# A change to a kernel

A Trainium2 kernel in raw Bass. Each change is traced through the code before it is run; then its result is given, and at the end why.

## The inputs

From the reference program:

~~~python
D_MODEL = 1024
BATCH = 1
SEQ = 256
DEPTH = 1
GRID_W = 64
CTX_LEN = 256
NORM_EPS = 1e-6
N_MOD = 6
NA_HEADS = 16
NA_HEAD_DIM = 64
NA_WIDTH = NA_HEADS * NA_HEAD_DIM
NA_KH = 8
NA_KW = 16
ROPE_BASE = 10000.0
SSD_WIDTH = 2 * D_MODEL
SSD_HEAD_DIM = 64
SSD_HEADS = SSD_WIDTH // SSD_HEAD_DIM
SSD_GROUPS = 4
SSD_STATE = 128
SSD_CONV = 5
SSD_CHUNK = 128
SSD_XBC = SSD_WIDTH + 2 * SSD_GROUPS * SSD_STATE
N_EXPERTS = 16
EXPERT_FF = 2048
EC_CAPACITY_FACTOR = 2
IN_COLS = 3 * NA_WIDTH + SSD_WIDTH + SSD_XBC + 2 * SSD_HEADS + 2 * D_MODEL
DEPTH_2 = 2
HEAD_DIM = 64
A_HEADS = 4
A_VDIM = 2 * HEAD_DIM
B_HEADS = 8
B_BRANCHES = ((128, 1), (512, 4), (2048, 16))
B_BLOCK = 128
C_HEADS = 16
C_Q_RANK = 384
C_KV_RANK = 256
C_NOPE = 64
C_ROPE = 32
C_VDIM = 64
C_SCALE = (C_NOPE + C_ROPE) ** -0.5
IDX_HEADS = 8
IDX_DIM = 64
IDX_ROPE = 32
TOPK_MAX = 256
Q_BLOCK = 128
D_FF = 4 * D_MODEL
PLE_DIM = 256
ROPE_THETA = 10000.0
EPS = 1e-6
N_EVEN = (DEPTH_2 + 1) // 2
F32 = jnp.float32
def setup_inputs(seed=0):
    out = dict(first_inputs(seed))
    for name, value in second_inputs(seed + 1).items():
        if name != "x":
            out[name + "_2"] = value
    return out
def setup_inputs(seed=0):
    import zlib
    import numpy as np
    out = dict(_drawn_inputs(seed))
    spreads = {}
    factors = {'norm_post_ffn': 3.268,
     'na_rpb': 7.136,
     'ssd_d_skip': 4.442,
     'g_cq_2': 2.743,
     'g_ckv_2': 5.435}
    for name, (base, spread) in spreads.items():
        noise = np.random.default_rng([zlib.crc32(name.encode()), seed]).standard_normal(out[name].shape)
        drawn = base * np.exp(spread * noise) if base else spread * noise
        out[name] = jnp.asarray(drawn.astype(out[name].dtype))
    for name, factor in factors.items():
        out[name] = (out[name] * factor).astype(out[name].dtype)
    return out
~~~

## The kernel

This version passes the check below. Parts that the changes do not touch are left out, as marked.

~~~python
from contextlib import ExitStack
import numpy as np
import concourse.bass as bass
from concourse import mybir
F32 = mybir.dt.float32
F32R = mybir.dt.float32r
ALU = mybir.AluOpType
ACT = mybir.ActivationFunctionType
AX = mybir.AxisListType
P = 128
L = 256
TT = L // P
D = 1024
KT = D // P
EPS = 1e-6
NEG = -1e30
HD = 64
# ... lines 18 to 20 left out
NA_HEADS, GRID_W, NA_KH, NA_KW = 16, 64, 8, 16
SSD_W, SSD_HEADS, SSD_G, SSD_N, CONV = 2048, 32, 4, 128, 5
GB = SSD_W // SSD_G // P
GH = SSD_HEADS // SSD_G
NE, FF, CAP = 16, 2048, 32
A_HEADS, B_HEADS = 4, 8
C_HEADS, CQ, CKV, CROPE, CNOPE = 16, 384, 256, 32, 64
# ... lines 28 to 30 left out
SKIP0 = 4 * SSD_HEADS + 4 * HD
# ... lines 32 to 50 left out
    one = lambda m: m.astype(f)
# ... lines 52 to 81 left out
    cc, ss = angles(tok, 16)
# ... lines 83 to 90 left out
    masks = np.stack([np.concatenate([m[:P, :P], m[P:, :]], 1) for m in (cmask, wmask)], 1).astype(f)
# ... lines 92 to 121 left out
    dr = r[None, :] - r[:, None] + NA_KH - 1
    dc = np.clip(w[None, :] - w[:, None] + NA_KW - 1, 0, 2 * NA_KW - 2)
    bias = np.where(ok[None], a["na_rpb"][0][:, dr, dc], f(NEG)).astype(f)
# ... lines 125 to 145 left out
def build(nc, d, out):
    es = ExitStack()
    with es:
        def sb(name, shape, dt=F32):
            return es.enter_context(nc.sbuf_tensor(name, shape, dt))
        def sem(name):
            return es.enter_context(nc.semaphore(name))
# ... lines 153 to 168 left out
        masks = sb("masks", [P, 2, 3 * P])
        pcol = sb("pcol", [P, NPCOL])
        heads = sb("heads", [P, SKIP0 + SSD_HEADS])
        router = sb("router", [P, KT, NE])
        mod = sb("mod", [P, 48])
# ... lines 174 to 180 left out
        epsc = sb("epsc", [P, 1])
        bank = [es.enter_context(nc.psum_tensor(f"bank{i}", [P, 512], F32)) for i in range(8)]
        def cm(name):
            i = CST.index(name) * P
            return cst[:, i:i + P]
# ... lines 186 to 190 left out
        ident, ones = cm("ident"), cm("ones")
# ... lines 192 to 195 left out
            def take(self, *dims):
                n = int(np.prod(dims))
                v = work[:, self.at:self.at + n]
                self.at += n
                assert self.at <= self.end, self.at
                if len(dims) == 1:
                    return v
                names = "abcde"[:len(dims)]
                return v.rearrange(f"p ({' '.join(names)}) -> p {' '.join(names)}", **dict(zip(names, dims)))
        consts_in = sem("consts_in")
        tables_in = sem("tables_in")
# ... lines 207 to 211 left out
        gemm_ready, gemm_freed = sem("gemm_ready"), sem("gemm_freed")
# ... lines 213 to 229 left out
            def link(ins):
                counts[id(s)] = counts.get(id(s), 0) + 1
                ins.then_inc(s, 1)
                eng.wait_ge(s, counts[id(s)])
# ... lines 234 to 241 left out
        GROUP, groups = {}, 0
# ... lines 243 to 251 left out
        SPLIT = []
        def chunk(name, src, kt, n, released=None, split=False):
# ... lines 254 to 348 left out
        hi_made, lo_made = sem("hi_made"), sem("lo_made")
# ... lines 350 to 357 left out
        def split_lower(dve, name):
            lo, hi = halves_of(name, ring_parts)
            dve.wait_ge(hi_made, SPLIT.index(name) + 1)
            dve.tensor_tensor(lo, halves_of(name, ring)[0], hi, ALU.subtract).then_inc(lo_made, 1)
        PIECE = 512
        def split_lower_pool(pool, name):
            lo, hi = halves_of(name, ring_parts)
            whole = halves_of(name, ring)[0]
            _, kt, n, _ = chunks[CHUNK[name]]
            pool.wait_ge(hi_made, SPLIT.index(name) + 1)
            for c in range(0, kt * n, PIECE):
                ins = pool.tensor_tensor(lo[:, c:c + PIECE], whole[:, c:c + PIECE], hi[:, c:c + PIECE], ALU.subtract)
            ins.then_inc(lo_made, 1)
        def split_after(split, eng, name):
            later = NAME_OF.get(CHUNK[name] + 3)
            if later in SPLIT:
                split(eng, later)
# ... lines 375 to 390 left out
        def feat_groups(pe, name, blocks, rows, t0, t1, first, n_groups):
            for i in range(n_groups):
                n, block = first + i, blocks + i
                w = split_chunk(pe, name if name in CHUNK else f"{name}_{block // 2}")
                c = block % 2 * P
                if n >= 4:
                    pe.wait_ge(gemm_freed, n - 3)
                for k in range(KT):
                    last = product3(pe, bank[n % 4][:, 0:t1 - t0], [x[:, k, c:c + P] for x in w], [x[:, k, t0:t1] for x in rows],
                                    k == 0, k == KT - 1)
                last.then_inc(gemm_ready, 1)
# ... lines 402 to 583 left out
        hT = hT_hi, hT_lo
# ... lines 585 to 588 left out
        cc = r1.take(KT, 2)
# ... lines 590 to 672 left out
            def turn(i):
                def some(pe):
                    if i == 0:
                        pe.wait_ge(gemm_freed, GROUP["ada11"] + 1)
                    last = ada_turn(pe, range(i, i + 2), ada_more, bank[7])
                    if i + 2 == n:
                        last.then_inc(ada_cols, 1)
                return some
# ... lines 681 to 760 left out
        def att_pe(pe, A, scores, value, between={}):
# ... lines 762 to 782 left out
        def att_dve(dve, A, after, lam_of=None, between={}):
# ... lines 784 to 838 left out
        def head_values(A, v, PT, heads, causal, first, store):
            def value(pe, u):
# ... lines 841 to 843 left out
                blk, side = h // 2, h % 2
# ... lines 845 to 867 left out
        AFTER_O = r2.at
# ... lines 869 to 936 left out
        def na_bias_pool(pool, hf, first, last):
# ... lines 938 to 940 left out
            for h in range(8 * hf + first, 8 * hf + last):
# ... lines 942 to 944 left out
        def na_scores_of(hf):
            def scores(pe, u, b):
                h, qt = u // 2, u % 2
                return pe.matmul(b[:, :], qz[:, h // 2, h % 2, qt * P:(qt + 1) * P], kT[:, h // 2, :], start=True, stop=True)
            return scores
        r3 = Region(AFTER_O)
# ... lines 951 to 957 stand in the diff
        GATES_AT = r3.at
        cin = r3.take(2, 2, L + 4)
        cacc = r3.take(3, 2, L)
        conv = r3.take(5, 2, L)
        convC = r3.take(L)
        bst = r3.take(TT, P)
        xdt = r3.take(2, TT, GB * P)
        xw = r3.take(2, TT, GB * P)
# ... lines 966 to 974 stand in the diff
        free = xw.rearrange("p d t n -> p (d t n)")
        av = free[:, 0:256].rearrange("p (t h) -> p t h", t=4)
# ... lines 977 to 979 left out
        sums = nc.dram_tensor("sums", (2, SSD_HEADS, L), F32).ap()
        TILES_OF = (((0, 0, 2, 0), (1, 2, 3, P)), ((0, 3, 4, 0), (1, 4, 6, 0)))
        (dt_abs, dt_exp, dt_one, dt_ln, dt_ready, acs_ready, acs_done, at_ready, wct_done, at_done, negA_done, ctxw_done,
         sums_out) = (sem(n) for n in (
# ... lines 984 to 994 stand in the diff
            return conv[:, b] if b < 5 else convC.unsqueeze(1)
        def x_block(pe, g, b):
            name, i, t1 = ((f"xs{g}", b, 2 * L), (f"b{g}", 0, 2 * L), (f"c{g}", 0, L))[max(0, b - GB + 1)]
            feat_groups(pe, name, i, hT, 0, t1, GROUP[f"xs{g}"] + b, 1)
        def dt_product(pe):
            w, n = split_chunk(pe, "dt"), GROUP["dt"]
            if n >= 4:
                pe.wait_ge(gemm_freed, n - 3)
            for i in range(4):
                for k in range(KT):
                    last = product3(pe, bank[n % 4][:, 64 * i:64 * i + 64], [x[:, k, i * P:(i + 1) * P] for x in hT], [x[:, k, :] for x in w],
                                    k == 0, k == KT - 1)
            last.then_inc(gemm_ready, 1)
        def dt_sums(pe):
# ... lines 1009 to 1014 left out
            le, ge, gt, lt = cm("le"), cm("ge"), cm("gt"), cm("lt")
# ... lines 1016 to 1023 left out
        def dt_turn(pe):
            pe.wait_ge(acs_done, 1)
            for t in range(TT):
                last = pe.transpose(bank[5][:, t * P:(t + 1) * P], acs[:, t, :], ident)
            last.then_inc(at_ready, 1)
# ... lines 1029 to 1034 left out
        def sums_act(act):
            act.wait_ge(acs_ready, 1)
            act.wait_ge(acs_done, 1)
            b = bank[4]
            act.activation(eacs, b[:, 0:128].rearrange("p (t h) -> p t h", t=TT), ACT.Exp).then_inc(ctxw_done, 1)
            act.activation(wctx, b[:, 128:256].rearrange("p (t h) -> p t h", t=TT), ACT.Exp).then_inc(ctxw_done, 1)
        def dt_dve(dve):
# ... lines 1042 to 1046 left out
            ps = bank[n % 4][:, 0:256].rearrange("p (t h) -> p t h", t=4)
            dve.tensor_tensor(x, ps, heads[:, 64:128].unsqueeze(1).broadcast_to([P, 4, 64]), ALU.add).then_inc(gemm_freed, 1)
# ... lines 1049 to 1051 left out
            dve.tensor_scalar(u, e, 1.0, None, ALU.add).then_inc(dt_one, 1)
# ... lines 1053 to 1060 left out
            link(dve.tensor_tensor(na, na, t, ALU.add))
            link(dve.scalar_tensor_tensor(dtv, x, 0.0, na, ALU.max, ALU.add))
            dve.wait_ge(negA_done, 1)
            dve.scalar_tensor_tensor(av, dtv, -1.0, nega.unsqueeze(1).broadcast_to([P, 4, 64]), ALU.mult, ALU.mult).then_inc(dt_ready, 1)
        def sums_dve(dve):
# ... lines 1066 to 1189 stand in the diff
                        pe.wait_ge(cb_done, g + 1)
                    for t in range(TT):
# ... lines 1192 to 1210 stand in the diff
                act.wait_ge(gemm_ready, n + 1)
                act.wait_ge(pad_zero, 1)
                if m >= 2:
                    act.wait_ge(conv_done, m - 1)
                s = 2 if b < 5 else 1
                act.copy(cin[:, m % 2, 0:s, 2:L + 2], bank[n % 4][:, 0:s * L].rearrange("p (s l) -> p s l", s=s)).then_inc(gemm_freed, 1)
            def silu(g, b):
# ... lines 1218 to 1233 stand in the diff
                act.activation(rstd, squares_bank(g)[:, 0:L], ACT.Sqrt, bias=epsc[:, :], scale=1.0 / (GB * P)).then_inc(y_std, 1)
            def take_gate(i):
                n = GROUP["gates"] + i
                act.wait_ge(gemm_ready, n + 1)
                act.copy(gT[:, i, :], bank[n % 4][:, 0:L]).then_inc(gemm_freed, 1)
                if i % 2 and i + 1 < EARLY_GATES:
# ... lines 1240 to 1295 stand in the diff
                if m >= 3:
                    dve.wait_ge(conv_silu, m - 2)
                s = 2 if b < 5 else 1
                c, x = cacc[:, m % 3, 0:s], cin[:, m % 2, 0:s]
                link(dve.tensor_scalar(c, x[:, :, 0:L], pc("conv_w", m * CONV), pc("conv_b", m), ALU.mult, ALU.add))
                for k in range(1, CONV):
                    ins = dve.scalar_tensor_tensor(c, x[:, :, k:k + L], pc("conv_w", m * CONV + k), c, ALU.mult, ALU.add)
                    if k < CONV - 1:
                        link(ins)
# ... lines 1305 to 1311 stand in the diff
            def spread(v):
                return v.unsqueeze(2).broadcast_to([P, GH, HD])
            def normalise(g):
                dve.wait_ge(y_std, g + 1)
# ... lines 1316 to 1396 stand in the diff
        gT = r4.take(16, L)
        UT_AT = r4.at
# ... lines 1399 to 1402 left out
        merged = sem("merged")
        o_rounded, o_made, y_rounded, y_made = sem("o_rounded"), sem("o_made"), sem("y_rounded"), sem("y_made")
# ... lines 1405 to 1415 left out
            feat_groups(pe, "gates", EARLY_GATES, hT, 0, L, GROUP["gates"] + EARLY_GATES, 16 - EARLY_GATES)
# ... lines 1417 to 1951 left out
        def ab_att_act(act):
# ... lines 1953 to 1957 left out
            act.activation(sub[:, 1, :], sub[:, 0, :], ACT.Sqrt, bias=epsc[:, :], scale=1.0 / P).then_inc(sub_std, 1)
            att_act(act, AB, AB.hooks[2])
            split_early_act(act, 0)
# ... lines 1961 to 1966 stand in the diff
            att_dve(dve, AA, after_a, lam_of=(lam[:, 5:6], first_map))
            dve.wait_ge(av_stored, 8)
            link(dve.tensor_tensor(oA2, oA, oA, ALU.mult))
            dve.tensor_reduce(sub[:, 0, :], oA2, AX.X, ALU.add).then_inc(sub_sum, 1)
            def scale_a(dve):
                dve.wait_ge(sub_std, 1)
                link(dve.reciprocal(sub[:, 2, :], sub[:, 1, :]))
# ... lines 1974 to 2014 left out
        def c_pe(pe):
# ... lines 2016 to 2053 left out
            def scores(pe, u, b):
                h, qt = u // 2, u % 2
                return pe.matmul(b[:, 0:causal_w(u)], q_c[:, h, qt * P:(qt + 1) * P], k_c[:, h, 0:causal_w(u)], start=True, stop=True)
# ... lines 2057 to 2060 left out
        def c_act(act):
            link = stepper(act, act_step)
            junk = acc.rearrange("p t l -> p (t l)")
            for i in range(4):
# ... lines 2065 to 2069 left out
                if c == 0:
# ... lines 2071 to 2073 left out
                    for j, n in enumerate((CQ, CKV)):
                        act.activation(stc[:, 4 + 2 * j + t:5 + 2 * j + t], stc[:, 2 * j + t:2 * j + t + 1], ACT.Sqrt, bias=epsc[:, :],
                                       scale=1.0 / n).then_inc(c_std, 1)
# ... lines 2077 to 2105 left out
        def c_dve(dve):
            link = stepper(dve, dve_step)
            def turned_block(i):
                b = bank[6 + i % 2]
                dve.wait_ge(ct_ready, i + 1)
                if 2 <= i < 5:
                    ins = dve.tensor_scalar(cqT[:, i - 2, :], b[:, 0:L], pc("cq", i - 2), None, ALU.mult)
                elif i >= 5:
                    ins = dve.tensor_scalar(ckvT[:, i - 5, :], b[:, 0:L], pc("ckv", i - 5), None, ALU.mult)
                elif i == 0:
                    for odd in range(2):
                        p = slice(64 - 64 * odd, 128 - 64 * odd)
                        ins = dve.tensor_copy(k_c[p, odd:C_HEADS:2, :], b[p, 0:L].unsqueeze(1).broadcast_to([64, C_HEADS // 2, L]))
                        if not odd:
                            link(ins)
                else:
                    ins = dve.tensor_copy(kiT, b[:, 0:L])
# ... lines 2123 to 2125 left out
            for t in range(TT):
                x = cct[:, t, r0:r0 + 64]
                xs = x.rearrange("p (g h j) -> p g h j", g=2, h=2)
# ... lines 2129 to 2156 left out
            for qt in range(TT):
                w = causal_w(qt)
                a, m = acc[:, qt, 0:w], mask_of(0, qt)
                for h in range(IDX_HEADS):
                    n = IDX_HEADS * qt + h
                    dve.wait_ge(ix_relu, n + 1)
                    dve.scalar_tensor_tensor(a, relu[:, n % 2, 0:w], wi[:, qt, h:h + 1], m if h == 0 else a, ALU.mult, ALU.add).then_inc(ix_added, 1)
                    dve.wait_ge(ix_added, n + 1)
            for qt in range(TT):
# ... lines 2166 to 2171 left out
                link(dve.tensor_tensor(bsel[:, qt, 0:w], a, m, ALU.add))
            dve.sem_inc(sel_done, 1)
            att_dve(dve, AC, AC.hooks[1])
# ... lines 2175 to 2181 stand in the diff
            sp.dma_start(cc, d["cc"]).then_inc(consts_in, 16)
            sp.dma_start(cst[:, :], d["cst"]).then_inc(consts_in, 16)
            sp.dma_start(pcol[:, :], d["pcol"]).then_inc(consts_in, 16)
            def load(c):
                src, kt, n, _ = chunks[c]
                if c >= SLOTS and chunks[c - SLOTS] is not None:
                    sp.wait_ge(*chunks[c - SLOTS][3])
                dst = ring[:, c % SLOTS, 0:kt * n].rearrange("p (t n) -> p t n", t=kt)
                sp.dma_start(dst, src).then_inc(slot_full[c % SLOTS], 16)
            for c in range(FE):
                if c == ADA_FIRST:
# ... lines 2193 to 2199 stand in the diff
                for w, rows, n in (("w_egate", 2 * P, FF), ("w_eup", 2 * P, FF), ("w_edown", 4 * P, D)):
                    for c in range(4):
# ... lines 2202 to 2208 left out
            def load_expert(e, first):
                for k, (src, kt) in enumerate(expert_sources(e)):
                    if k < 4:
                        sp.wait_ge(*(chunks[FE - SLOTS + k][3] if first else expert_left(8 + k, e - 1)))
                    else:
                        sp.wait_ge(*expert_left(k - 4, e))
                    s = (FE + k) % SLOTS
                    sp.dma_start(ring[:, s, :].rearrange("p (t n) -> p t n", t=kt), src).then_inc(slot_full[s], 16)
# ... lines 2217 to 2219 left out
            for c in range(FE + 12 * NE, len(chunks)):
                if c < FE + 12 * NE + SLOTS:
                    sp.wait_ge(*expert_left(8 + c - FE - 12 * NE, NE - 1))
                load(c)
            sp.wait_ge(x_done, 4 * 8)
# ... lines 2225 to 2227 left out
        def _(pe):
# ... lines 2229 to 2259 left out
        def _(act):
# ... lines 2261 to 2295 left out
        def _(dve):
# ... lines 2297 to 2328 left out
        def _(pool):
            ada_pool(pool)
            end_stage(pool, "pool")
            for hf in range(2):
                if hf == 0:
                    split_after(split_lower_pool, pool, "ada2")
# ... lines 2335 to 2337 left out
                for name in next_splits(hf):
                    split_lower_pool(pool, name)
                end_stage(pool, "pool")
            ssd_pool(pool)
# ... lines 2342 to 2347 stand in the diff
                if l == 0:
                    split_lower_pool(pool, "aq_0")
                    end_stage(pool, "pool")
                    split_lower_pool(pool, "aq_1")
# ... lines 2352 to 2376 left out
~~~

## The check

Each version is built for the chip and then run in the instruction-level simulator with its race detector on. The run must end, and the outputs must be finite and agree with the reference within bounds. A version can fail by a data race, a semaphore race, a deadlock, NaN or inf, wrong values, a read of memory that it has not written, or a refusal by the build. The simulator fills memory that was never written with NaN and refuses most reads of bytes that still belong to an earlier tile. The race detector takes semaphore waits and drains, with what follows from them, as order. Queue order serves between TensorE's matmuls and transposes, except in the row-tile case below; on another engine it does not order a compute instruction's write after an earlier compute instruction's read, whatever the distance. It also counts as data races, when nothing orders them, two engines on one PSUM bank and 32-partition quadrant, reads included; two matmuls from different row tiles of one tiling mode into one bank and quadrant; and two Pool instructions in which different Q7 cores both read or both write the same 16 partitions, the cores being counted from each operand's start partition. A wait on an engine's compute instruction covers its earlier compute instructions. Most reads of SBUF or PSUM bytes last written under another tensor's name are refused, padding included.

## Change 1, to the kernel above

~~~diff
--- before.py
+++ after.py
@@ -951,7 +951,7 @@
         yT = r3.take(16, L)
         AFTER_Y = r3.at
         dtv = r3.take(4, 64)
-        nacs = r3.take(TT, 64)
+        acs_at = r3.take(TT, 64)
         eacs = r3.take(TT, 64)
         wctx = r3.take(TT, 64)
         zs = r3.take(GB, L)
@@ -966,9 +966,11 @@
         h0 = r3.take(2, GB * P)
         yoff = r3.take(TT, GB * P)
         yo2 = r3.take(GB * P)
-        EMS = 3
+        EMS = 4
         cbm = r3.take(6, P)
-        Em = r3.take(EMS, 6, P)
+        Em = r3.take(EMS - 1, 6, P)
+        def decays(n):
+            return Em[:, n % EMS] if n % EMS < EMS - 1 else masks[:, :, :].rearrange("p m (c l) -> p (m c) l", l=P)
         abc = r3.take(2, 2, L)
         ysq, rstd = r3.take(2, L), r3.take(L)
         sp = xdt.rearrange("p d t n -> p (d t n)")[:, 0:6 * 256].rearrange("p (i t h) -> p i t h", i=6, t=4)
@@ -984,11 +986,11 @@
             "dt_abs", "dt_exp", "dt_one", "dt_ln", "dt_ready", "acs_ready", "acs_done", "at_ready", "wct_done", "at_done",
             "negA_done", "ctxw_done", "sums_out"))
         (pad_zero, conv_done, conv_silu, xt_ready, xt_done, xw_done, h0_ready, h0_done, yoff_ready, yoff_done, cb_ready,
-         cb_done, seg_added, seg_exp, seg_done, y_ready, y_gated, y_sq, y_tot, y_std, y_norm) = (sem(n) for n in (
+         cb_done, seg_lowered, seg_exp, seg_done, y_ready, y_gated, y_sq, y_tot, y_std, y_norm) = (sem(n) for n in (
              "pad_zero", "conv_done", "conv_silu", "xt_ready", "xt_done", "xw_done", "h0_ready", "h0_done", "yoff_ready",
-             "yoff_done", "cb_ready", "cb_done", "seg_added", "seg_exp", "seg_done", "y_ready", "y_gated", "y_sq",
+             "yoff_done", "cb_ready", "cb_done", "seg_lowered", "seg_exp", "seg_done", "y_ready", "y_gated", "y_sq",
              "y_tot", "y_std", "y_norm"))
-        seg_added_b = sem("seg_added_b")
+        masks_in = sem("masks_in")
         abc_in = [sem(f"abc_in{i}") for i in range(2)]
         XB = GB + 2
         def conv_of(b):
@@ -1066,124 +1068,62 @@
             link = stepper(dve, dve_step)
             dve.wait_ge(acs_ready, 1)
             ps = bank[4][:, 0:128].rearrange("p (t h) -> p t h", t=TT)
-            link(dve.tensor_scalar(nacs, ps, -1.0, None, ALU.mult))
+            link(dve.tensor_copy(acs_at, ps))
             dve.tensor_copy(acs[:, :, 0:64], ps).then_inc(acs_done, 1)
             dve.wait_ge(ctxw_done, 2)
             dve.tensor_tensor(wctx, wctx, dtv[:, 2:4, :], ALU.mult).then_inc(wct_done, 1)
             dve.wait_ge(at_ready, 1)
             dve.tensor_copy(AT, bank[5][:, 0:L]).then_inc(at_done, 1)
-        def add_decays(eng, n, dr, done):
-            eng.wait_ge(abc_in[n % 2], 16 * (n // 2 + 1))
-            if n >= EMS:
-                eng.wait_ge(y_ready, n - EMS + 1)
-            for s, c0, c1, l0 in TILES_OF[dr]:
-                c = 32 * dr + n
-                eng.tensor_scalar(Em[:, n % EMS, c0:c1, :].rearrange("p c l -> p (c l)"), abc[:, n % 2, dr, l0:l0 + (c1 - c0) * P],
-                                  nacs[:, s, c:c + 1], 0.0, ALU.add, ALU.min).then_inc(done, 1)
-        SPLIT_AT = {4: "xs{}_0", 6: "xs{}_1"}
-        EARLY_GATES = 12
         def ssd_pool(pool):
-            split_after(split_lower_pool, pool, "dt")
-            split_after(split_lower_pool, pool, "xs0_0")
+            units = SPLIT[SPLIT.index("b0"):SPLIT.index("gates_7") + 1]
+            split_lower_pool(pool, units[0])
             pool.wait_ge(at_done, 1)
             pool.dma_start(sums.rearrange("d h l -> (d h) l"), AT[0:64, :]).then_inc(sums_out, 16)
-            pool.wait_ge(sums_out, 16)
-            for n in range(SSD_HEADS + 2):
-                if n == 2:
-                    for name in ("xs0_1", "b0", "c0"):
-                        split_after(split_lower_pool, pool, name)
-                if n >= 2:
-                    add_decays(pool, n - 2, 1, seg_added_b)
-                    g, i = divmod(n - 2, GH)
-                    if i == 0 and 0 < g:
-                        split_after(split_lower_pool, pool, f"b{g}")
-                        split_after(split_lower_pool, pool, f"c{g}")
-                    if i in (1, 2) and g + 1 < SSD_G:
-                        split_after(split_lower_pool, pool, f"z{g}_{i - 1}")
-                    elif i in SPLIT_AT and g + 1 < SSD_G:
-                        split_after(split_lower_pool, pool, SPLIT_AT[i].format(g + 1))
-                if n < SSD_HEADS:
-                    if n >= 2:
-                        pool.wait_ge(seg_added, 2 * n - 2)
-                        pool.wait_ge(seg_added_b, 2 * n - 2)
-                    pool.dma_start(abc[:, n % 2], sums[:, n, :].partition_broadcast(P)).then_inc(abc_in[n % 2], 16)
-            pool.wait_ge(lo_made, SPLIT.index("gates_5"))
-            for u in range(2, EARLY_GATES // 2 - 1):
-                split_after(split_lower_pool, pool, f"gates_{u}")
-        def product(pe, g, r):
-            n = GH * g + r
-            blk, side = r // 2, r % 2
+            for name in units[1:]:
+                split_lower_pool(pool, name)
+        EARLY_GATES = 12
+        def pair_product(pe, g, blk):
             nb = GB * g + blk
             o = bank[4 + blk % 2]
-            if side == 0:
-                pe.wait_ge(yoff_done, 2 * g + 2)
-                if blk >= 2:
-                    pe.wait_ge(y_gated, nb - 1)
-                for t in range(TT):
-                    pe.matmul(o[:, t * P:(t + 1) * P], yoff[:, t, blk * P:(blk + 1) * P], ident, start=t == 0, stop=False,
-                              skip_group_check=True)
-            pe.wait_ge(seg_done, n + 1)
-            oh = o[64 * side:64 * side + 64, :]
+            pe.wait_ge(yoff_done, g + 1)
+            if blk >= 2:
+                pe.wait_ge(y_gated, nb - 1)
+            for t in range(TT):
+                pe.matmul(o[:, t * P:(t + 1) * P], yoff[:, t, blk * P:(blk + 1) * P], ident, start=t == 0, stop=False,
+                          skip_group_check=True)
+            pe.wait_ge(seg_done, 2 * nb + 2)
             for dr in range(2):
                 for s, c0, c1, l0 in TILES_OF[dr]:
-                    last = pe.matmul(oh[:, l0:l0 + (c1 - c0) * P], xdt[:, dr, s, r * HD:(r + 1) * HD], Em[:, n % EMS, c0:c1, :],
-                                     start=False, stop=True, skip_group_check=True)
+                    for side in range(2):
+                        r = 2 * blk + side
+                        last = pe.matmul(o[64 * side:64 * side + 64, l0:l0 + (c1 - c0) * P], xdt[:, dr, s, r * HD:(r + 1) * HD],
+                                         decays(GH * g + r)[:, c0:c1, :], start=False, stop=True, skip_group_check=True)
             last.then_inc(y_ready, 1)
         def squares_bank(g):
             return bank[4 if g < SSD_G - 1 else 6]
-        def squares_sum(pe, g):
-            for blk in range(GB):
+        def squares_sum(pe, g, blocks):
+            for blk in blocks:
                 pe.wait_ge(y_sq, GB * g + blk + 1)
                 pe.matmul(squares_bank(g)[:, 0:L], ones, ysq[:, blk % 2, :], start=blk == 0, stop=blk == GB - 1).then_inc(y_tot, 1)
         def ssd_pe(pe):
-            dt_product(pe)
-            for g in range(SSD_G + 1):
-                for i in range(GH):
-                    if g < SSD_G and i < XB:
-                        x_block(pe, g, i)
-                    elif g == SSD_G:
-                        feat_groups(pe, "gates", i, hT, 0, L, GROUP["gates"] + i, 1)
-                    if g:
-                        product(pe, g - 1, i)
-                    elif i == 1:
-                        dt_sums(pe)
-                    elif i == 2:
-                        dt_turn(pe)
-                if g == SSD_G:
-                    for i in range(GH, EARLY_GATES):
-                        feat_groups(pe, "gates", i, hT, 0, L, GROUP["gates"] + i, 1)
-                        if i == GH:
-                            squares_sum(pe, g - 1)
-                    break
-                def gate_block(b, g=g):
-                    feat_groups(pe, f"z{g}", b, hT, 0, L, GROUP[f"z{g}"] + b, 1)
-                def turn(i, g=g):
-                    n = 5 * g + i
-                    pe.wait_ge(conv_silu, XB * g + (GB + 1 if i == 4 else GB))
-                    if i >= 2:
-                        pe.wait_ge(xt_done, n - 1)
-                    elif g:
-                        pe.wait_ge(yoff_done, 2 * g)
-                    for b in range(GB if i < 4 else TT):
-                        src = conv[:, b, i // 2, (i % 2) * P:(i % 2 + 1) * P] if i < 4 else conv[:, 4, 1, b * P:(b + 1) * P]
-                        last = pe.transpose(bank[6 + i % 2][:, b * P:(b + 1) * P], src, ident)
-                    last.then_inc(xt_ready, 1)
-                gate_block(0)
-                turn(0)
-                turn(1)
-                gate_block(1)
-                if g:
-                    pe.wait_ge(y_gated, GB * g)
-                    squares_sum(pe, g - 1)
-                turn(2)
-                turn(3)
-                turn(4)
-                gate_block(2)
+            def turn(g, i):
+                n = 5 * g + i
+                pe.wait_ge(conv_silu, XB * g + (GB + 1 if i == 4 else GB))
+                if i >= 2:
+                    pe.wait_ge(xt_done, n - 1)
+                elif g:
+                    pe.wait_ge(yoff_done, g)
+                for b in range(GB if i < 4 else TT):
+                    src = conv[:, b, i // 2, (i % 2) * P:(i % 2 + 1) * P] if i < 4 else conv[:, 4, 1, b * P:(b + 1) * P]
+                    last = pe.transpose(bank[6 + i % 2][:, b * P:(b + 1) * P], src, ident)
+                last.then_inc(xt_ready, 1)
+            def scores(g):
                 pe.wait_ge(conv_silu, XB * g + XB)
                 pe.wait_ge(xt_done, 5 * g + 4)
                 for s in range(TT):
                     last = pe.matmul(bank[7][:, s * L:(s + 1) * L], conv[:, 4, 0, s * P:(s + 1) * P], convC, start=True, stop=True)
                 last.then_inc(cb_ready, 1)
+            def states(g):
                 pe.wait_ge(xt_done, 5 * g + 5)
                 for dr in range(2):
                     if dr == 1:
@@ -1192,19 +1132,84 @@
                         pe.wait_ge(xw_done, 4 * g + 2 * t + dr + 1)
                         last = pe.matmul(bank[6 + dr][:, :], bst[:, t, :], xw[:, dr, t, :], start=t == 0, stop=t == TT - 1)
                     last.then_inc(h0_ready, 1)
-                gate_block(3)
-                pe.wait_ge(h0_done, 2 * g + 2)
+            def carried(g):
                 if g:
                     pe.wait_ge(y_std, g)
-                for t in range(TT):
-                    for dr in range(2):
-                        last = pe.matmul(bank[4 + 2 * t + dr][:, :], convC[:, t * P:(t + 1) * P], h0[:, dr, :], start=True, stop=True)
-                    last.then_inc(yoff_ready, 1)
+                for dr in range(2):
+                    pe.wait_ge(h0_done, 2 * g + dr + 1)
+                    for t in range(TT):
+                        pe.matmul(bank[4 + 2 * t + dr][:, :], convC[:, t * P:(t + 1) * P], h0[:, dr, :], start=True, stop=True).then_inc(yoff_ready, 1)
+            def gate_block(g, b):
+                feat_groups(pe, f"z{g}", b, hT, 0, L, GROUP[f"z{g}"] + b, 1)
+            def gates(i):
+                feat_groups(pe, "gates", i, hT, 0, L, GROUP["gates"] + i, 1)
+            dt_product(pe)
+            for g in range(SSD_G):
+                x_block(pe, g, 0)
+                if g:
+                    states(g - 1)
+                x_block(pe, g, 1)
+                if g:
+                    carried(g - 1)
+                else:
+                    dt_sums(pe)
+                x_block(pe, g, 2)
+                if g == 0:
+                    dt_turn(pe)
+                for i in range(3):
+                    x_block(pe, g, 3 + i)
+                    if g:
+                        pair_product(pe, g - 1, i)
+                gate_block(g, 0)
+                gate_block(g, 1)
+                if g:
+                    pair_product(pe, g - 1, 3)
+                turn(g, 0)
+                turn(g, 1)
+                if g:
+                    pe.wait_ge(y_gated, GB * g - 1)
+                    squares_sum(pe, g - 1, (0, 1))
+                gate_block(g, 2)
+                turn(g, 2)
+                turn(g, 3)
+                gate_block(g, 3)
+                if g:
+                    squares_sum(pe, g - 1, (2, 3))
+                turn(g, 4)
+                scores(g)
+            g = SSD_G - 1
+            gates(0)
+            states(g)
+            gates(1)
+            carried(g)
+            for blk in range(GB):
+                gates(2 * blk + 2)
+                gates(2 * blk + 3)
+                pair_product(pe, g, blk)
+            gates(10)
+            squares_sum(pe, g, (0, 1))
+            gates(11)
+            squares_sum(pe, g, (2, 3))
         def ssd_act(act):
-            def head_exp(n):
-                act.wait_ge(seg_added, 2 * n + 2)
-                act.wait_ge(seg_added_b, 2 * n + 2)
-                act.activation(Em[:, n % EMS], Em[:, n % EMS], ACT.Exp).then_inc(seg_exp, 1)
+            def bring_sums(n):
+                act.dma_start(abc[:, n % 2], sums[:, n, :].partition_broadcast(P)).then_inc(abc_in[n % 2], 16)
+            def decay_head(n):
+                act.wait_ge(abc_in[n % 2], 16 * (n // 2 + 1))
+                if n >= EMS:
+                    act.wait_ge(y_ready, (n - EMS) // 2 + 1)
+                e = decays(n)
+                for dr in range(2):
+                    for s, c0, c1, l0 in TILES_OF[dr]:
+                        last = act.activation(e[:, c0:c1, :].rearrange("p c l -> p (c l)"), abc[:, n % 2, dr, l0:l0 + (c1 - c0) * P],
+                                              ACT.Relu, bias=acs_at[:, s, 32 * dr + n:32 * dr + n + 1], scale=-1.0)
+                last.then_inc(seg_lowered, 1)
+                act.wait_ge(seg_lowered, n + 1)
+                if n + 2 < SSD_HEADS:
+                    bring_sums(n + 2)
+                act.activation(e, e, ACT.Exp, scale=-1.0).then_inc(seg_exp, 1)
+            def decay_heads(g, first, last):
+                for r in range(first, last):
+                    decay_head(GH * g + r)
             def take_block(g, b):
                 m = XB * g + b
                 n = GROUP[f"xs{g}"] + b
@@ -1218,16 +1223,27 @@
                 m = XB * g + b
                 act.wait_ge(conv_done, m + 1)
                 if g:
-                    act.wait_ge(yoff_ready, 2 * g)
+                    act.wait_ge(yoff_ready, 4 * g)
                 s = 2 if b < 5 else 1
                 act.activation(conv_of(b), cacc[:, m % 3, 0:s], ACT.Silu).then_inc(conv_silu, 1)
-            def squares(g):
-                for blk in range(GB):
+            def gate(g, b):
+                n = GROUP[f"z{g}"] + b
+                act.wait_ge(gemm_ready, n + 1)
+                if g:
+                    act.wait_ge(y_gated, GB * (g - 1) + b + 1)
+                act.activation(zs[:, b, :], bank[n % 4][:, 0:L], ACT.Silu).then_inc(gemm_freed, 1)
+            def take_states(g):
+                for dr in range(2):
+                    act.wait_ge(h0_ready, 2 * g + dr + 1)
+                    act.copy(h0[:, dr, :], bank[6 + dr][:, :]).then_inc(h0_done, 1)
+            def squares(g, blocks):
+                for blk in blocks:
                     nb = GB * g + blk
                     act.wait_ge(y_gated, nb + 1)
                     if nb >= 2:
                         act.wait_ge(y_tot, nb - 1)
                     act.activation(ysq[:, blk % 2, :], yT[:, nb, :], ACT.Square).then_inc(y_sq, 1)
+            def root(g):
                 act.wait_ge(y_tot, GB * g + GB)
                 if g:
                     act.wait_ge(y_norm, GB * g)
@@ -1240,56 +1256,75 @@
                     split_after(split_upper, act, f"gates_{i // 2}")
             dt_act(act)
             split_after(split_upper, act, "dt")
-            for g in range(SSD_G + 1):
-                for i in range(GH):
-                    if g and i + 1 < GH:
-                        head_exp(GH * (g - 1) + i + 1)
-                    if g < SSD_G and i < XB:
-                        take_block(g, i)
-                        if i in (2, 4):
-                            silu(g, i - 2)
-                            silu(g, i - 1)
-                        if i + 3 in SPLIT_AT:
-                            split_after(split_upper, act, SPLIT_AT[i + 3].format(g))
-                    if g < SSD_G and i >= XB:
-                        split_after(split_upper, act, f"{'bc'[i - XB]}{g}")
-                    if g == SSD_G:
-                        take_gate(i)
-                    if g == 0 and i == 1:
-                        sums_act(act)
-                if g == SSD_G:
-                    squares(g - 1)
-                    for i in range(GH, EARLY_GATES):
-                        take_gate(i)
-                    break
-                silu(g, XB - 2)
-                silu(g, XB - 1)
-                def gate(b, g=g):
-                    n = GROUP[f"z{g}"] + b
-                    act.wait_ge(gemm_ready, n + 1)
-                    if b == 0 and g:
-                        act.wait_ge(y_gated, GB * g)
-                    act.activation(zs[:, b, :], bank[n % 4][:, 0:L], ACT.Silu).then_inc(gemm_freed, 1)
-                gate(0)
-                gate(1)
+            for g in range(SSD_G):
+                take_block(g, 0)
                 if g:
-                    squares(g - 1)
+                    take_states(g - 1)
+                take_block(g, 1)
+                if g:
+                    decay_heads(g - 1, 0, 2)
+                else:
+                    sums_act(act)
+                split_after(split_upper, act, f"xs{g}_0")
+                if g:
+                    decay_heads(g - 1, 2, 4)
+                take_block(g, 2)
+                silu(g, 0)
+                silu(g, 1)
+                take_block(g, 3)
+                silu(g, 2)
+                if g:
+                    decay_heads(g - 1, 4, 6)
+                else:
+                    act.wait_ge(sums_out, 16)
+                    bring_sums(0)
+                    bring_sums(1)
+                split_after(split_upper, act, f"xs{g}_1")
+                take_block(g, 4)
+                if g:
+                    decay_heads(g - 1, 6, 8)
+                silu(g, 3)
+                take_block(g, 5)
+                split_after(split_upper, act, f"b{g}")
+                silu(g, 4)
+                silu(g, 5)
+                gate(g, 0)
+                gate(g, 1)
+                if g:
+                    squares(g - 1, (0, 1))
+                split_after(split_upper, act, f"c{g}")
+                gate(g, 2)
+                if g:
+                    squares(g - 1, (2, 3))
                 split_after(split_upper, act, f"z{g}_0")
+                gate(g, 3)
                 act.wait_ge(xt_ready, 5 * g + 5)
                 act.wait_ge(xt_done, 5 * g + 4)
                 act.copy(bst, bank[6][:, 0:2 * P].rearrange("p (t n) -> p t n", t=TT)).then_inc(xt_done, 1)
-                gate(2)
-                for dr in range(2):
-                    act.wait_ge(h0_ready, 2 * g + dr + 1)
-                    act.copy(h0[:, dr, :], bank[6 + dr][:, :]).then_inc(h0_done, 1)
-                gate(3)
+                if g:
+                    root(g - 1)
                 split_after(split_upper, act, f"z{g}_1")
-                head_exp(GH * g)
+            g = SSD_G - 1
+            take_gate(0)
+            take_states(g)
+            take_gate(1)
+            decay_heads(g, 0, 4)
+            for blk in range(GB):
+                take_gate(2 * blk + 2)
+                take_gate(2 * blk + 3)
+                if blk < 2:
+                    decay_heads(g, 4 + 2 * blk, 6 + 2 * blk)
+            squares(g, (0, 1))
+            take_gate(10)
+            squares(g, (2, 3))
+            take_gate(11)
+            root(g)
         def ssd_dve(dve):
             link = stepper(dve, dve_step)
-            def mask_head(n):
-                dve.wait_ge(seg_exp, n + 1)
-                dve.tensor_tensor(Em[:, n % EMS], Em[:, n % EMS], cbm, ALU.mult).then_inc(seg_done, 1)
+            def mask_heads(g, first, last):
+                for n in range(GH * g + first, GH * g + last):
+                    dve.wait_ge(seg_exp, n + 1)
+                    dve.tensor_tensor(decays(n), decays(n), cbm, ALU.mult).then_inc(seg_done, 1)
             def convolve(g, b):
                 m = XB * g + b
                 dve.wait_ge(gemm_freed, GROUP[f"xs{g}"] + b + 1)
@@ -1305,7 +1340,7 @@
                 ins.then_inc(conv_done, 1)
             def gate_heads(g, blk):
                 nb = GB * g + blk
-                dve.wait_ge(y_ready, GH * g + 2 * blk + 2)
+                dve.wait_ge(y_ready, nb + 1)
                 dve.tensor_tensor(yT[:, nb, :], bank[4 + blk % 2][:, 0:L], zs[:, blk, :], ALU.mult).then_inc(y_gated, 1)
             def per_head(v):
                 return v.rearrange("p (r d) -> p r d", r=GH)
@@ -1316,81 +1351,93 @@
                 link(dve.reciprocal(rstd, rstd))
                 for nb in range(GB * g, GB * g + GB):
                     dve.scalar_tensor_tensor(yT[:, nb, :], yT[:, nb, :], pc("ssd_norm", nb), rstd, ALU.mult, ALU.mult).then_inc(y_norm, 1)
-            LAST_SPLITS = {0: "gates_1", 2: "gates_2", 4: "gates_3", 6: "gates_4"}
+            def weight(g, i):
+                dve.wait_ge(xt_ready, 5 * g + i + 1)
+                src = per_head(bank[6 + i % 2][:, :])
+                if i < 2:
+                    if g and i == 0:
+                        dve.wait_ge(y_ready, GB * g)
+                    elif i == 0:
+                        dve.wait_ge(sums_out, 16)
+                    link(dve.tensor_tensor(per_head(yoff[:, i, :]), src,
+                                           spread(heads[:, SKIP0 + GH * g:SKIP0 + GH * g + GH]), ALU.mult))
+                for dr in range(2):
+                    h = slice(32 * dr + GH * g, 32 * dr + GH * g + GH)
+                    if i < 2:
+                        ins = dve.tensor_tensor(per_head(xdt[:, dr, i, :]), src, spread(dtv[:, i, h]), ALU.mult)
+                        if dr == 0:
+                            link(ins)
+                    else:
+                        ins = dve.tensor_tensor(per_head(xw[:, dr, i - 2, :]), src, spread(wctx[:, i - 2, h]), ALU.mult)
+                        ins.then_inc(xw_done, 1)
+                if i >= 2:
+                    dve.wait_ge(xw_done, 4 * g + 2 * (i - 1))
+                    ins = dve.drain()
+                ins.then_inc(xt_done, 1)
+            def mask_scores(g):
+                dve.wait_ge(cb_ready, g + 1)
+                if g:
+                    dve.wait_ge(seg_done, GH * g)
+                cb = bank[7]
+                le, ge = cm("le"), cm("ge")
+                link(dve.tensor_tensor(cbm[:, 0, :], cb[:, 0:P], le, ALU.mult))
+                link(dve.tensor_copy(cbm[:, 1, :], cb[:, P:L]))
+                link(dve.tensor_tensor(cbm[:, 2, :], cb[:, L + P:2 * L], le, ALU.mult))
+                link(dve.tensor_tensor(cbm[:, 3, :], cb[:, 0:P], ge, ALU.mult))
+                link(dve.tensor_copy(cbm[:, 4, :], cb[:, L:L + P]))
+                dve.tensor_tensor(cbm[:, 5, :], cb[:, L + P:2 * L], ge, ALU.mult).then_inc(cb_done, 1)
+            def add_carried(g):
+                for dr in range(2):
+                    for t in range(TT):
+                        dve.wait_ge(yoff_ready, 4 * g + 2 * dr + t + 1)
+                        w = spread(eacs[:, t, 32 * dr + GH * g:32 * dr + GH * g + GH])
+                        link(dve.tensor_tensor(per_head(yo2), per_head(bank[4 + 2 * t + dr][:, :]), w, ALU.mult))
+                        ins = dve.tensor_tensor(yoff[:, t, :], yoff[:, t, :], yo2, ALU.add)
+                        if dr == 0 or t == 0:
+                            link(ins)
+                ins.then_inc(yoff_done, 1)
+                dve.wait_ge(yoff_done, g + 1)
             dve.memset(cin, 0.0).then_inc(pad_zero, 1)
             dt_dve(dve)
-            for g in range(SSD_G + 1):
-                for i in range(GH):
-                    if g:
-                        if i == 0:
-                            mask_head(GH * (g - 1))
-                        if i >= 3 and i % 2 == 1:
-                            gate_heads(g - 1, (i - 3) // 2)
-                        if i + 2 < GH:
-                            add_decays(dve, GH * (g - 1) + i + 2, 0, seg_added)
-                        if i + 1 < GH:
-                            mask_head(GH * (g - 1) + i + 1)
-                    if g > 1 and i == (1 if g == SSD_G else XB):
+            for g in range(SSD_G):
+                convolve(g, 0)
+                convolve(g, 1)
+                if g:
+                    add_carried(g - 1)
+                    mask_heads(g - 1, 0, 2)
+                else:
+                    sums_dve(dve)
+                convolve(g, 2)
+                if g:
+                    mask_heads(g - 1, 2, 4)
+                convolve(g, 3)
+                if g:
+                    gate_heads(g - 1, 0)
+                convolve(g, 4)
+                if g:
+                    gate_heads(g - 1, 1)
+                    mask_heads(g - 1, 4, 6)
+                convolve(g, 5)
+                if g:
+                    gate_heads(g - 1, 2)
+                    if g > 1:
                         normalise(g - 2)
-                    if g == SSD_G and i in LAST_SPLITS:
-                        if i == 0:
-                            dve.wait_ge(lo_made, SPLIT.index("gates_1"))
-                        split_lower(dve, LAST_SPLITS[i])
-                    if g < SSD_G and i < XB:
-                        convolve(g, i)
-                    if g == 0 and i == 1:
-                        sums_dve(dve)
-                if g:
-                    gate_heads(g - 1, GB - 1)
-                if g < SSD_G:
-                    for i in range(4):
-                        dve.wait_ge(xt_ready, 5 * g + i + 1)
-                        src = per_head(bank[6 + i % 2][:, :])
-                        if i < 2:
-                            if g and i == 0:
-                                dve.wait_ge(y_ready, GH * g)
-                            elif i == 0:
-                                dve.wait_ge(sums_out, 16)
-                            link(dve.tensor_tensor(per_head(yoff[:, i, :]), src,
-                                                   spread(heads[:, SKIP0 + GH * g:SKIP0 + GH * g + GH]), ALU.mult))
-                        for dr in range(2):
-                            h = slice(32 * dr + GH * g, 32 * dr + GH * g + GH)
-                            if i < 2:
-                                ins = dve.tensor_tensor(per_head(xdt[:, dr, i, :]), src, spread(dtv[:, i, h]), ALU.mult)
-                                if dr == 0:
-                                    link(ins)
-                            else:
-                                ins = dve.tensor_tensor(per_head(xw[:, dr, i - 2, :]), src, spread(wctx[:, i - 2, h]), ALU.mult)
-                                ins.then_inc(xw_done, 1)
-                        if i >= 2:
-                            dve.wait_ge(xw_done, 4 * g + 2 * (i - 1))
-                            ins = dve.drain()
-                        ins.then_inc(xt_done, 1)
-                    dve.wait_ge(cb_ready, g + 1)
-                    if g:
-                        dve.wait_ge(seg_done, GH * g)
-                    cb = bank[7]
-                    le, ge = cm("le"), cm("ge")
-                    link(dve.tensor_tensor(cbm[:, 0, :], cb[:, 0:P], le, ALU.mult))
-                    link(dve.tensor_copy(cbm[:, 1, :], cb[:, P:L]))
-                    link(dve.tensor_tensor(cbm[:, 2, :], cb[:, L + P:2 * L], le, ALU.mult))
-                    link(dve.tensor_tensor(cbm[:, 3, :], cb[:, 0:P], ge, ALU.mult))
-                    link(dve.tensor_copy(cbm[:, 4, :], cb[:, L:L + P]))
-                    dve.tensor_tensor(cbm[:, 5, :], cb[:, L + P:2 * L], ge, ALU.mult).then_inc(cb_done, 1)
-                if g < SSD_G:
-                    for i in range(2):
-                        add_decays(dve, GH * g + i, 0, seg_added)
-                    for t in range(TT):
-                        dve.wait_ge(yoff_ready, 2 * g + t + 1)
-                        for dr in range(2):
-                            w = spread(eacs[:, t, 32 * dr + GH * g:32 * dr + GH * g + GH])
-                            link(dve.tensor_tensor(per_head(yo2), per_head(bank[4 + 2 * t + dr][:, :]), w, ALU.mult))
-                            ins = dve.tensor_tensor(yoff[:, t, :], yoff[:, t, :], yo2, ALU.add)
-                            if dr == 0:
-                                link(ins)
-                        ins.then_inc(yoff_done, 1)
-                        dve.wait_ge(yoff_done, 2 * g + t + 1)
-            normalise(SSD_G - 1)
+                    mask_heads(g - 1, 6, 8)
+                    gate_heads(g - 1, 3)
+                for i in range(4):
+                    weight(g, i)
+                mask_scores(g)
+            g = SSD_G - 1
+            add_carried(g)
+            mask_heads(g, 0, 4)
+            normalise(g - 1)
+            gate_heads(g, 0)
+            mask_heads(g, 4, 6)
+            gate_heads(g, 1)
+            mask_heads(g, 6, 8)
+            gate_heads(g, 2)
+            gate_heads(g, 3)
+            normalise(g)
         r4 = Region(AFTER_Y)
         r4.take(GATES_AT - AFTER_Y)
         assert r4.at == GATES_AT
@@ -1961,6 +2008,7 @@
             close_act(act, ATTENTION, rows_ready, [ROWS["o0"] + j + 1 for j in range(4)], tmp_o)
         def ab_att_dve(dve):
             link = stepper(dve, dve_step)
+            dve.wait_ge(masks_in, 16)
             def after_a(dve, u):
                 dve.wait_ge(av_ready, u + 1)
                 dve.tensor_copy(oA[:, u, :], bank[4 + u % 2][:, 0:P]).then_inc(av_stored, 1)
@@ -2175,7 +2223,7 @@
             dve.wait_ge(grow_loaded, 48)
             close_dve(dve, LATENT, tmp_c, pc("mlp_pre2", 8, 8), parts=True)
         out_in = sem("out_in")
-        N_CONSTS, N_TABLES = 3, 5
+        N_CONSTS, N_TABLES = 3, 4
         block = es.enter_context(nc.Block())
         @block.sync
         def _(sp):
@@ -2193,7 +2241,6 @@
                     sp.dma_start(heads[:, :], d["heads"].partition_broadcast(P).rearrange("q o n -> q (o n)")).then_inc(tables_in, 16)
                     sp.dma_start(tab_na, d["tab"][:, 0:4, :]).then_inc(tables_in, 16)
                     sp.dma_start(tokt[:, :, :, :], d["tokt"]).then_inc(tables_in, 16)
-                    sp.dma_start(masks[:, :, :], d["masks"]).then_inc(tables_in, 16)
                     sp.dma_start(router[:, :, :], d["w_router"].rearrange("(t p) n -> p t n", p=P)).then_inc(tables_in, 16)
                 load(c)
             def expert_sources(e):
@@ -2342,6 +2389,7 @@
             end_stage(pool, "pool")
             end_stage(pool, "pool")
             pool.dma_start(tab, d["tab"][:, 4:8, :]).then_inc(tab_in, 16)
+            pool.dma_start(masks[:, :, :], d["masks"]).then_inc(masks_in, 16)
             route_pool(pool)
             end_stage(pool, "pool")
             for l in range(2):
~~~

### Trace

1. Inventory, in diff order.
- `nacs` becomes `acs_at`, same shape.
- `EMS` goes 3→4. `Em` keeps three slots, and slot 3 is the `masks` tensor viewed as 6×128.
- Semaphores `seg_added` and `seg_added_b` go; `seg_lowered` and `masks_in` come.
- `sums_dve` copies the sums unnegated.
- `ssd_pool` keeps the lower splits and one DMA.
- `product` per head becomes `pair_product` (banks 4/5); `y_ready` now counts pairs.
- `ssd_pe`, `ssd_act`, `ssd_dve` are reordered; `yoff_ready` counts 4 per group, `yoff_done` 1.
- ACT makes the decays (Relu, then Exp) and issues the `abc` DMAs.
- The `masks` load moves from `sp` to `pool`; `N_TABLES` goes 5→4; `ab_att_dve` waits on `masks_in`.

2. Arithmetic of the decays. Before: `min(abc + nacs, 0)`, then Exp. Now Relu of `-abc + acs_at`, then `Exp` with `scale=-1.0`. Since exp(-max(a-b,0)) = exp(min(b-a,0)), the values agree. `TILES_OF` covers c 0–2, 2–3, 3–4, 4–6, so all six blocks are written before Exp reads them. The bias is a [P,1] SBUF operand, legal on ScalarE; the Trainium skill's ScalarE page gives func(scale*in+bias).

3. Does `masks` serve as slot 3? [P,2,384] split into c=3, l=128 has m stride 384 = 3·128, so (m c) merges. First use is n=3: Relu writes it, Exp follows `seg_lowered` ≥ 4. The bytes carry the name `masks` throughout. The table DMA is now `pool.dma_start(masks[:, :, :], ...)` after two `end_stage` calls, beside the `tab` load. The body of `end_stage` is left out. DVE waits `masks_in` 16 before `att_dve`; `c_dve` comes later on that engine. `sp` has four table loads left (heads, tab_na, tokt, router), matching `N_TABLES` = 4.

4. Slot and `abc` reuse. Head n waits `y_ready >= (n-4)//2+1`: n=4 needs 1 (pair 0, heads 0 and 1), n=27 needs 12 (pair 11, heads 22 and 23). Both hold the reader of slot n%4. `abc_in[n%2]` for n=0, 2, 30 wants 16, 32, 256. `bring_sums(n+2)` is issued only after `seg_lowered >= n+1`, so ACT's reads are complete and one DMA is in flight per semaphore. The first two follow `sums_out` 16. Pool no longer waits on it, but ACT and `weight(0,0)` do, which also protects `AT`.

5. PSUM pairs. Identity matmuls cover all 128 partitions with start on t=0; the head products accumulate. The two sides use different column quadrants with K=128, so no row tiles differ. `seg_done >= 2*nb+2` for nb=0 is 2, for nb=15 is 32. Bank 4+blk%2 is reused at blk 2 after `y_gated >= nb-1`, i.e. 4g+1, which is blk 0 gated. At blk 0 and 1, `yoff_done >= g+1` covers DVE's reads of banks 4–7.

6. Carried states. `carried` writes 4+2t+dr after `h0_done` 2g+dr+1: dr=0 touches 4 and 6, dr=1 touches 5 and 7, and ACT has copied 6 or 7 by then. Bank 4 also held the squares, and `y_std >= g` follows ACT's read. Bank 5 held pair 3: `squares` for blk 3 waits `y_gated` 4g, and PE waits that `y_sq`. `yoff_ready` counts dr outer, t inner, and `add_carried` waits `4g+2dr+t+1` in the same order. Each first multiply is linked, as are the adds except the last, which `yoff_done` covers.

7. Is `cbm` ordered before `mask_heads` on DVE? The last writer only increments `cb_done`. PE's `states` waits `cb_done` before dr=1, `carried` follows, and `add_carried` waits its `yoff_ready`; the order follows through PE. Overwriting `cbm` waits `seg_done` 8g.

8. Deadlock, middle trip g=1.
- PE: x0, states, x1, carried, x2, x3, pair 0, x4, pair 1, x5, pair 2, z0, z1, pair 3.
- ACT: take 0, states, take 1, heads 0–3, take 2, silus 0/1, take 3, silu 2, heads 4/5 (need pair 0), take 4, heads 6/7 (need pair 1), silu 3, take 5.
- DVE: conv 0/1, carried, masks 0–3 around conv 2, conv 3, gate 0, conv 4, gate 1, masks 4/5, conv 5, gate 2, masks 6/7, gate 3.

Pair 0 needs masks 0/1 only; pair 1 needs masks 2/3, before conv 3. Pair 2 needs gate 0 and masks 4/5, which need heads 4/5 after pair 0. Conv 5 needs `conv_silu` of silu 2, already issued. `silu` waits `yoff_ready` 4, after `carried`. No cycle.

9. Tail of the trip. `squares_sum` (0,1) waits `y_gated` 3, so bank 4's pair 2 is read. ACT's squares (2,3) need `y_tot` from the first two. `turn` 2 needs weight 0, after gate 3. `root(0)` follows. For g=2, `root(1)` waits `y_norm` 4, given by `normalise(0)` in that same DVE trip, before the weights. For the last trip, heads 4/5 follow pair 0 and heads 6/7 follow pair 1; bank 6 takes the squares after `yoff_done`. `take_gate(11)` comes after squares (2,3), while PE issues gates 11 before its last sums. This ends.

10. Splits. ACT's upper splits run dt, xs, xs, b, c, z, z per group, then the gates; the pairs (2i, 2i+1) end with gates_7 at i=9. Pool lower-splits `b0` to `gates_7` in `SPLIT` order, waiting `hi_made` each time, now with no second writer of `lo_made`. The list's construction is left out; the old calls imply the same order. `b0` needs only the split after `dt`, so Pool reaches the sums DMA before ACT waits for it.

11. Region overlaps. `gT` lies over `cin` (1040 columns), `cacc` (to 2576) and part of `conv[:,0]`. Gates 0 and 1 hit only `cin`, read by DVE and closed by ACT's `conv_done` 24. Gate 4 reaches `cacc`, which ACT's own silu read; `scores` waits `conv_silu` 24, then `h0_ready` returns to ACT. `conv[:,0]` was read by turns before that. `xdt` and `yoff` rewrites wait `y_ready` 4g. `zs` rewrites wait `y_gated` 4(g-1)+b+1.

12. Weighing. No fault was reached in the printed lines. The riskiest new access is the decay slot in `masks`, closed by `(n - EMS) // 2 + 1`, the stage ends before the Pool load, and `masks_in`. What stays unseen is `end_stage`, the order of `SPLIT`, and any other reader of `masks`. The forecast is a pass.

Verdict before the run: it passes the check (chance of passing: 80 in 100).

### Result

The version passed the check. It also gave the right result on a Trainium2 chip.

## Why change 1 passed

A near version was refused by the build:

~~~text
AssertionError: tensor_scalar on nc.gpsimd: op0=add and op1=pow must each be one of bypass, add, subtract, mult, max, min, is_equal, is_gt, is_ge, is_le, is_lt, the Pool engine's TENSOR_SCALAR op set (neuron-cc: NCC_IXCG966 "Instruction engine check failed (Pool)"; a bit-vector op pair is a Vector-engine-only form there, NCC_IBIR766). not_equal and the bit-vector ops run on nc.vector.tensor_scalar; divide, pow, mod and abs_max on neither engine's tensor_scalar
  line 2376, in build: @block.gpsimd
  line 2389, in _: ssd_pool(pool)
  line 1084, in ssd_pool: root(pool, int(name[1:]) - 2)
[cut]
~~~

From that version to this one:

~~~diff
--- before.py
+++ after.py
@@ -1081,15 +1081,5 @@
             pool.dma_start(sums.rearrange("d h l -> (d h) l"), AT[0:64, :]).then_inc(sums_out, 16)
             for name in units[1:]:
-                if name[0] == "b" and name != "b1":
-                    root(pool, int(name[1:]) - 2)
                 split_lower_pool(pool, name)
-                if name == "gates_1":
-                    root(pool, SSD_G - 2)
-            root(pool, SSD_G - 1)
-        def root(pool, g):
-            pool.wait_ge(y_tot, GB * g + GB)
-            if g:
-                pool.wait_ge(y_norm, GB * g)
-            pool.tensor_scalar(rstd, squares_bank(g)[:, 0:L], EPS, -0.5, ALU.add, ALU.pow).then_inc(y_std, 1)
         EARLY_GATES = 12
         def pair_product(pe, g, blk):
@@ -1253,5 +1243,10 @@
                     if nb >= 2:
                         act.wait_ge(y_tot, nb - 1)
-                    act.activation(ysq[:, blk % 2, :], yT[:, nb, :], ACT.Square, scale=(GB * P) ** -0.5).then_inc(y_sq, 1)
+                    act.activation(ysq[:, blk % 2, :], yT[:, nb, :], ACT.Square).then_inc(y_sq, 1)
+            def root(g):
+                act.wait_ge(y_tot, GB * g + GB)
+                if g:
+                    act.wait_ge(y_norm, GB * g)
+                act.activation(rstd, squares_bank(g)[:, 0:L], ACT.Sqrt, bias=epsc[:, :], scale=1.0 / (GB * P)).then_inc(y_std, 1)
             def take_gate(i):
                 n = GROUP["gates"] + i
@@ -1307,4 +1302,6 @@
                 act.wait_ge(xt_done, 5 * g + 4)
                 act.copy(bst, bank[6][:, 0:2 * P].rearrange("p (t n) -> p t n", t=TT)).then_inc(xt_done, 1)
+                if g:
+                    root(g - 1)
                 split_after(split_upper, act, f"z{g}_1")
             g = SSD_G - 1
@@ -1322,4 +1319,5 @@
             squares(g, (2, 3))
             take_gate(11)
+            root(g)
         def ssd_dve(dve):
             link = stepper(dve, dve_step)
@@ -1351,4 +1349,5 @@
             def normalise(g):
                 dve.wait_ge(y_std, g + 1)
+                link(dve.reciprocal(rstd, rstd))
                 for nb in range(GB * g, GB * g + GB):
                     dve.scalar_tensor_tensor(yT[:, nb, :], yT[:, nb, :], pc("ssd_norm", nb), rstd, ALU.mult, ALU.mult).then_inc(y_norm, 1)
~~~

The new `root(g)` turns the sums of squares in PSUM into `rstd`. It needs an engine that may read PSUM and has the function. The line that keeps it right is `act.activation(rstd, squares_bank(g)[:, 0:L], ACT.Sqrt, bias=epsc[:, :], ...)` on ScalarE, followed by `link(dve.reciprocal(rstd, rstd))` on VectorE.

The near version put `root` on Pool: `pool.tensor_scalar(rstd, squares_bank(g)[:, 0:L], EPS, -0.5, ALU.add, ALU.pow)`. The message gives the rule: both ops must be in Pool's set, and `pow` is in neither engine's `tensor_scalar`. Tracing stopped at the first call, with `name` being `b2` if `SPLIT` runs in order. By the Trainium skill's PSUM page GpSimd cannot touch PSUM either, so that operand was a second bar (not run).

The order is also closed. `act.wait_ge(y_tot, GB * g + GB)` waits for all four sums, and `act.wait_ge(y_norm, GB * g)` keeps the earlier `rstd` until its readers end. `normalise(g - 2)` stands early enough in each trip for that wait. The other large risk, `masks` lent as decay slot 3, is held by `(n - EMS) // 2 + 1` and by the later load with `masks_in`. The run passed, and so did the chip.

The trace in hindsight. The forecast was right. Steps 4, 6, 8 and 9 decided it: recounted, 12 for n=27, `y_tot` 1 and 2 for the second pair of squares, and `y_norm` 4, 8, 12 for the last three roots all hold. No step tested `root`'s engine, function and PSUM operand, the place where the near version broke; steps 6 and 9 treat only its ordering.

Step 11 is false in "part of conv[:,0]" for `gT`: its 16·256 = 4096 columns pass 2576 + 512 = 3088 and reach `conv[:,2]`. Only the 12 early gates (3072) stop inside `conv[:,0]`, so the conclusion for this stage stands.

Steps 3 and 10 rested on left-out lines: `end_stage`, the `SPLIT` order and the readers of `masks`. The pass settles those doubts for this run.

To carry over. When a function such as a reciprocal root is moved between engines, check each op against that engine's op set and each operand's memory (PSUM is closed to GpSimd), besides the semaphore counts.
